# A change to a kernel

A Trainium2 kernel in raw Bass. Each change is traced through the code before it is run; then its result is given, and at the end why.

## The inputs

From the reference program:

~~~python
D_MODEL = 1024
BATCH = 1
SEQ = 1024
DEPTH = 2
A_HEADS = 8
A_HEAD_DIM = 64
A_WIDTH = A_HEADS * A_HEAD_DIM
IDX_HEADS = 8
IDX_DIM = 64
TOPK_MAX = 256
Q_BLOCK = 128
REL_BUCKETS = 32
REL_MAX_DIST = 128
B_HEADS = 4
B_KEY_DIM = 64
B_VAL_DIM = 128
B_KEY_WIDTH = B_HEADS * B_KEY_DIM
B_VAL_WIDTH = B_HEADS * B_VAL_DIM
GATE_RANK = 16
GATE_NORMALIZER = 16.0
GLA_CHUNK = 64
LRU_WIDTH = D_MODEL
LRU_BLOCKS = 4
LRU_BLOCK_DIM = LRU_WIDTH // LRU_BLOCKS
CONV_WIDTH = 4
LRU_C = 8.0
EPS = 1e-6
N_EVEN = (DEPTH + 1) // 2
N_ODD = DEPTH // 2
EVEN_SPLIT_SIZES = (
    A_WIDTH, A_WIDTH, A_WIDTH, A_WIDTH,
    IDX_HEADS * IDX_DIM, IDX_DIM, IDX_HEADS,
    B_KEY_WIDTH, B_KEY_WIDTH, B_VAL_WIDTH,
    B_VAL_WIDTH, GATE_RANK,
)
EVEN_IN = sum(EVEN_SPLIT_SIZES)
MIX_WIDTH_EVEN = A_WIDTH + B_VAL_WIDTH
kernel_name = "hybrid_dsa_gla_rglru_sandwich"
_drawn_inputs = setup_inputs
def setup_inputs(seed: int = 0) -> dict:
    key = jax.random.key(seed)
    ks = jax.random.split(key, 20)
    f32 = jnp.float32
    def nrm(k, shape, scale):
        return jax.random.normal(k, shape, f32) * scale
    u = jax.random.uniform(ks[16], (N_ODD, LRU_WIDTH), f32, 0.9, 0.999)
    a0 = u ** (1.0 / LRU_C)
    return {
        'x': nrm(ks[0], (BATCH, SEQ, D_MODEL), 1.0),
        'rel_bias': nrm(ks[1], (REL_BUCKETS, A_HEADS), 0.2),
        'pre_norm': 1.0 + nrm(ks[2], (DEPTH, D_MODEL), 0.05),
        'post_norm': 1.0 + nrm(ks[3], (DEPTH, D_MODEL), 0.05),
        'even_w_in': nrm(ks[4], (N_EVEN, D_MODEL, EVEN_IN), D_MODEL ** -0.5),
        'even_gate_w2': nrm(ks[5], (N_EVEN, GATE_RANK, B_KEY_WIDTH), GATE_RANK ** -0.5),
        'even_gate_b2': nrm(ks[6], (N_EVEN, B_KEY_WIDTH), 0.1),
        'even_w_out': nrm(ks[7], (N_EVEN, MIX_WIDTH_EVEN, D_MODEL), MIX_WIDTH_EVEN ** -0.5),
        'odd_w_in': nrm(ks[8], (N_ODD, D_MODEL, 2 * LRU_WIDTH), D_MODEL ** -0.5),
        'odd_conv_w': nrm(ks[9], (N_ODD, CONV_WIDTH, LRU_WIDTH), CONV_WIDTH ** -0.5),
        'odd_conv_b': nrm(ks[10], (N_ODD, LRU_WIDTH), 0.02),
        'odd_w_a': nrm(ks[11], (N_ODD, LRU_BLOCKS, LRU_BLOCK_DIM, LRU_BLOCK_DIM), LRU_BLOCK_DIM ** -0.5),
        'odd_b_a': nrm(ks[12], (N_ODD, LRU_WIDTH), 0.02),
        'odd_w_x': nrm(ks[13], (N_ODD, LRU_BLOCKS, LRU_BLOCK_DIM, LRU_BLOCK_DIM), LRU_BLOCK_DIM ** -0.5),
        'odd_b_x': nrm(ks[14], (N_ODD, LRU_WIDTH), 0.02),
        'odd_lambda': jnp.log(a0) - jnp.log1p(-a0),
        'odd_w_out': nrm(ks[15], (N_ODD, LRU_WIDTH, D_MODEL), LRU_WIDTH ** -0.5),
    }
def setup_inputs(seed=0):
    import zlib
    import numpy as np
    out = dict(_drawn_inputs(seed))
    spreads = {}
    factors = {'rel_bias': 3.087, 'odd_b_a': 22.387, 'odd_b_x': 8.0}
    for name, (base, spread) in spreads.items():
        noise = np.random.default_rng([zlib.crc32(name.encode()), seed]).standard_normal(out[name].shape)
        drawn = base * np.exp(spread * noise) if base else spread * noise
        out[name] = __import__('jax').numpy.asarray(drawn.astype(out[name].dtype))
    for name, factor in factors.items():
        out[name] = (out[name] * factor).astype(out[name].dtype)
    return out
~~~

## The kernel

This version passes the check below. Parts that the changes do not touch are left out, as marked.

~~~python
from contextlib import ExitStack, contextmanager
import numpy as np
import concourse.bass as bass
from concourse import mybir
F32 = mybir.dt.float32
F32R = mybir.dt.float32r
BF16 = mybir.dt.bfloat16
I32 = mybir.dt.int32
ALU = mybir.AluOpType
ACT = mybir.ActivationFunctionType
P = 128
T = 1024
D = 1024
NT = T // P
KD = D // P
HALF = 512
A_HEADS, A_DIM = 8, 64
PAIRS = A_HEADS // 2
TOPK = 256
B_HEADS, B_KEY, B_VAL = 4, 64, 128
CHUNK = 64
NCH = T // CHUNK
RANK = 16
BUCKETS, MAX_DIST = 32, 128
NEAR = 2 * P
LRU_BLOCKS = 4
EPS = 1e-6
LRU_C = 8.0
NEG = -3.0e38
AQ, AK, AV, AG = 0, 512, 1024, 1536
IQ, IK, BQ, BV, BG, BLR = 2048, 2560, 2632, 3144, 3656, 4168
IW_BLR_AT = 96
QBS = list(range(TOPK // P, NT))
GROUPS = ([2, 5, 7], [3, 4, 6])
COL = {qb: n for n, qb in enumerate(GROUPS[0] + GROUPS[1])}
BITS = 31
LOGIT_SCALE = (A_DIM ** -0.5, 1.0)
def pieces(w):
    return (1, w) if w <= HALF else (2, w // 2)
class Tally:
    def __init__(self, sem):
        self.sem, self.n = sem, 0
    def __call__(self, ins, by=1):
        ins.then_inc(self.sem, by)
        self.n = self.n + by
        return ins
@contextmanager
def rounds(eng, count, *per_round):
    bases = [t.n for t, _ in per_round]
    with eng.Fori(0, count) as i:
        for (t, step), base in zip(per_round, bases):
            t.n = base + i * step
        yield i
    for (t, step), base in zip(per_round, bases):
        t.n = base + count * step
def build(nc, x, rel_bias, pre_norm, post_norm, even_w_in, even_gate_w2, gate_b2, even_w_out,
          odd_w_in, odd_channels, odd_w_a, odd_w_x, odd_w_out, near_buckets, out):
    ctx = ExitStack()
    KB = 1024
    BASE = 16512
    R0, R1, R2, R3 = BASE, BASE + 64 * KB, BASE + 128 * KB, BASE + 168 * KB
    R4 = R3 + 39424
    def at(name, shape, dt, offset):
        return nc.alloc_sbuf_tensor_at(name, shape, dt, offset=offset)
    def dram(name, shape):
        return nc.dram_tensor(name, shape, F32).ap()
    def sem(name):
        return ctx.enter_context(nc.semaphore(name))
# ... lines 69 to 73 left out
    xc = at("xc", [P, 2, T], F32, R0 + 32 * KB)
    xcH = at("xcH", [P, 2, T], F32R, R0 + 40 * KB)
# ... lines 76 to 108 left out
    def score_of(qb):
        return score[:, sc_off[qb]:sc_off[qb] + (qb + 1) * P]
    def mask_of(qb):
        return mask[:, mk_off[qb]:mk_off[qb] + (qb + 1) * P]
# ... lines 113 to 117 left out
    SM = R1 + 40 * KB + 256
# ... lines 119 to 167 left out
    t_r = at("t_r", [P, T], F32, R3 + 12 * KB)
    t_i = at("t_i", [P, T], F32, R3 + 16 * KB)
    t_a = at("t_a", [P, T], F32, R3 + 20 * KB)
    t_t = at("t_t", [P, T], F32, R3 + 24 * KB)
    silu_g = at("silu_g", [P, 2, T], F32, R0 + 56 * KB)
    xr = at("xr", [P, T + 4], F32, R3 + 28 * KB)
# ... lines 174 to 189 left out
    conv_w = small[:, 68:100].rearrange("p (c j) -> p c j", j=4)
    conv_b, bias_a, bias_x = small[:, 100:108], small[:, 108:116], small[:, 116:124]
    lam, lam_e, lam_p, lam_n = (small[:, 124 + 8 * n:132 + 8 * n] for n in range(4))
    lam_z = small[:, 164:172]
    ps = ctx.enter_context(nc.psum_tensor("ps", [P, 8, HALF], F32))
# ... lines 195 to 200 left out
    def row(a):
        return bass.AP(tensor=a.tensor, offset=a.offset, ap=[[0, P], [1, D]])
    C_BQK, C_BV, C_AG, C_BG, C_AV, C_PAIR, C_WOE, C_ODD, C_WOO = 4, 8, 12, 16, 20, 24, 32, 40, 56
    def dst_slot(c):
        return c % 2 if C_PAIR <= c < C_WOE else c % 4
    Q_IQ, Q_MIX, Q_IW, Q_BQK, Q_BV, Q_AG, Q_BG, Q_GATE, Q_AV, Q_PAIR = 0, 8, 10, 11, 19, 35, 43, 51, 55, 71
    def used_up(c):
        if c < C_BQK:
            return 2 * c + 2
        if c < C_BV:
            return Q_BQK + 2 * (c - C_BQK) + 2
        if c < C_AG:
            return Q_BV + NT * ((c - C_BV) // 2 + 1)
        if c < C_AV:
            return Q_AG + 2 * (c - C_AG) + 2
        return Q_AV + NT * ((c - C_AV) // 2 + 1)
    small_in = sem("small_in")
    x_in = [sem("x_in0"), sem("x_in1")]
    raw_in = [sem("raw_in0"), sem("raw_in1")]
# ... lines 220 to 246 left out
    xr_ready, conv_done, xch_done, xcl_done = sem("xr_ready"), sem("conv_done"), sem("xch_done"), sem("xcl_done")
    odd_full, xr_pad, sgg_done, silu_g_done = sem("odd_full"), sem("xr_pad"), sem("sgg_done"), sem("silu_g_done")
    gate_full, gate_sig, decay_done, tanh_done, ratio_done, mult_done, y_done = (
        sem(n) for n in ("gate_full", "gate_sig", "decay_done", "tanh_done", "ratio_done", "mult_done", "y_done"))
    x2_in, o2_out = [sem("x2_in0"), sem("x2_in1")], [sem("o2_out0"), sem("o2_out1")]
    ys_hi, ys_lo, mix2_full, post2_rms, post2_done, x2_ready = (sem(n) for n in ("ys_hi", "ys_lo", "mix2_full", "post2_rms", "post2_done", "x2_ready"))
    dve_step, act_step, pool_step, pe_step = sem("dve_step"), sem("act_step"), sem("pool_step"), sem("pe_step")
    S_BANK = [2, 4]
    def keys(qb):
        return max(NEAR, (qb + 1) * P)
    UNITS = [(e, qb) for e in range(2) for qb in range(NT)]
# ... lines 258 to 263 left out
    NU, NG = len(UNITS), len(TURNS)
    block = ctx.enter_context(nc.Block())
    @block.sync
    def _(sp):
        def load_raw(c):
            if c >= 2:
                sp.wait_ge(w_lo, c - 1)
            starts = {0: IQ, C_BQK: BQ, C_BV: BV, C_AG: AG, C_BG: BG, C_AV: AV}
            if c < C_PAIR:
                at_col = starts[c // 4 * 4] + c % 4 * P
                src = w_even[:, :, at_col:at_col + P]
            elif c < C_WOE:
                at_col = (AQ, AK)[c % 2] + (c - C_PAIR) // 2 * P
                src = w_even[:, :, at_col:at_col + P]
            elif c < C_ODD or c >= C_WOO:
                k = c - (C_WOE if c < C_ODD else C_WOO)
                w = even_w_out if c < C_ODD else odd_w_out
                sp.dma_start(raw_row[:, c % 2, :], w[0, k * P:(k + 1) * P, :]).then_inc(raw_in[c % 2], 16)
                return
            else:
                n, j = divmod(c - C_ODD, 4)
                at_col = j // 2 * D + (2 * n + j % 2) * P
                src = w_odd[:, :, at_col:at_col + P]
            sp.dma_start(raw[:, c % 2, :, :], src).then_inc(raw_in[c % 2], 16)
        def load_x(t):
            if t >= 2:
                sp.wait_ge(h_ready, t - 1)
            sp.dma_start(xt0[:, t % 2, :], x[0, t * P:(t + 1) * P, :]).then_inc(x_in[t % 2], 16)
# ... lines 292 to 317 left out
        for c in range(C_AG, C_AV):
            for hf in range(2):
                sp.wait_ge(proj_free, Q_AG + 2 * (c - C_AG) + hf + 1)
                sp.dma_start(gate_d[c - C_AG, :, hf * HALF:(hf + 1) * HALF], gst[:, hf, :]).then_inc(gate_out[hf], 16)
            if c + 3 < C_AV + 2:
                load_raw(c + 3)
# ... lines 324 to 331 left out
        for p in range(PAIRS):
# ... lines 333 to 340 left out
            for e in range(2):
# ... lines 342 to 344 left out
                for dst, half in ((qS[0:64, e, :], stH[src, 0, :]), (qS[64:P, e, :], stL[src, 0, :]),
                                  (kSH[0:64, e, :], stH[src, 1, :]), (kSH[64:P, e, :], stH[src, 1, :]),
                                  (kSL[0:64, e, :], stL[src, 1, :]), (kSL[64:P, e, :], stL[src, 1, :])):
                    sp.dma_start(dst.bitcast(F32), half.bitcast(F32)).then_inc(stacked[e], 16)
                if p:
                    sp.wait_ge(near_ready, NU * (p - 1) + NT * (e + 1))
# ... lines 351 to 373 left out
            if t >= 1 and t - 1 < NT:
                u = t - 1
                sp.wait_ge(x1_ready, u + 1)
                sp.dma_start(x1_d[u * P:(u + 1) * P, :], xt1[:, u % 2, :]).then_inc(x1_out[u % 2], 16)
        for e in range(2):
            sp.wait_ge(x1_out[e], 16 * NT // 2)
        sp.wait_ge(h1_ready, NT)
        def load_gates(n):
            for g, w in enumerate((odd_w_a, odd_w_x)):
                sp.dma_start(gw_raw[:, g, :, :], w[0, n].rearrange("(k p) e -> p k e", p=P)).then_inc(gw_in, 16)
        load_gates(0)
        for n in range(LRU_BLOCKS):
            for j in range(4):
                c = C_ODD + 4 * n + j + 2
                load_raw(c)
            if n + 1 < LRU_BLOCKS:
                sp.wait_ge(gw_lo, n + 1)
                load_gates(n + 1)
        sp.wait_ge(y_done, KD + 2)
        sp.dma_start(wpost[:, :], row(post_norm[1])).then_inc(row_in, 16)
        for t in range(2):
            sp.dma_start(xt2[:, t % 2, :], x1_d[t * P:(t + 1) * P, :]).then_inc(x2_in[t % 2], 16)
        for k in range(2, KD):
            load_raw(C_WOO + k)
        for t in range(NT):
            sp.wait_ge(x2_ready, t + 1)
            sp.dma_start(out[0, t * P:(t + 1) * P, :], tmp2[:, t % 2, :]).then_inc(o2_out[t % 2], 16)
            if t + 2 < NT:
                sp.dma_start(xt2[:, t % 2, :], x1_d[(t + 2) * P:(t + 3) * P, :]).then_inc(x2_in[t % 2], 16)
        for e in range(2):
            sp.wait_ge(o2_out[e], 16 * NT // 2)
    @block.gpsimd
    def _(pool):
        def low(c):
            pool.wait_ge(w_hi, c + 1)
            if C_WOE <= c < C_ODD or c >= C_WOO:
                k = c - (C_WOE if c < C_ODD else C_WOO)
                hi, lo = (woH, woL) if c < C_ODD else (w2oH, w2oL)
                pool.tensor_tensor(lo[:, k, :], raw_row[:, c % 2, :], hi[:, k, :].bitcast(F32), ALU.subtract).then_inc(w_lo, 1)
            else:
                s = dst_slot(c)
                pool.tensor_tensor(wL[:, s, :, :], raw[:, c % 2, :, :], wH[:, s, :, :].bitcast(F32), ALU.subtract).then_inc(w_lo, 1)
# ... lines 416 to 475 left out
        def low_pair(c, s):
            pool.wait_ge(w_hi, c + 1)
            pool.tensor_tensor(wL[:, s, :, :], raw[:, s, :, :], wH[:, s, :, :].bitcast(F32), ALU.subtract).then_inc(w_lo, 1)
        def near_bias(p, u):
            e, qb = UNITS[u]
            w = min(NEAR, (qb + 1) * P)
            if u % NT == 0:
                pool.wait_ge(near_in[e], 16 * p + 16)
            pool.wait_ge(s_masked, NU * p + u + 1)
            dst = mask_of(qb)[:, (qb + 1) * P - w:]
            pool.tensor_tensor(dst, nearm[:, qb, NEAR - w:NEAR], near[:, e, NEAR - w:NEAR], ALU.add).then_inc(near_ready, 1)
        with rounds(pool, PAIRS - 1) as p:
            for u in range(NU):
# ... lines 489 to 508 left out
        def low_odd(c, s):
            pool.wait_ge(w_hi, c + 1)
            pool.tensor_tensor(wL[:, s, :, :], raw[:, s % 2, :, :], wH[:, s, :, :].bitcast(F32), ALU.subtract).then_inc(w_lo, 1)
        def low_gates(n):
            pool.wait_ge(gw_hi, n + 1)
            pool.tensor_tensor(gwL[:, :, :, :], gw_raw[:, :, :, :], gwH[:, :, :, :].bitcast(F32), ALU.subtract).then_inc(gw_lo, 1)
        def odd_weights(n, last):
            low_odd(C_ODD + 4 * n + 2, 2)
            low_odd(C_ODD + 4 * n + 3, 3)
            low_gates(n)
            if not last:
                low_odd(C_ODD + 4 * n + 4, 0)
                low_odd(C_ODD + 4 * n + 5, 1)
# ... lines 522 to 533 left out
    def _(act):
        def high(c):
            act.wait_ge(raw_in[c % 2], 16 * (c // 2 + 1))
            if C_WOE <= c < C_ODD or c >= C_WOO:
                k = c - (C_WOE if c < C_ODD else C_WOO)
                if c < C_ODD:
                    act.wait_ge(proj_full, Q_PAIR + 4 * PAIRS)
                else:
                    act.wait_ge(odd_full, 5 + 8 * LRU_BLOCKS)
                act.activation((woH if c < C_ODD else w2oH)[:, k, :], raw_row[:, c % 2, :], ACT.Copy).then_inc(w_hi, 1)
                return
            if 4 <= c < C_PAIR + 2:
                act.wait_ge(proj_full, used_up(c - 4))
            act.activation(wH[:, dst_slot(c), :, :], raw[:, c % 2, :, :], ACT.Copy).then_inc(w_hi, 1)
        steps = Tally(act_step)
        def own(ins):
            steps(ins)
            act.wait_ge(act_step, steps.n)
        def square(t, tile, ss, junk):
            own(act.activation(junk[:, :], tile, ACT.Square, accum_out=ss[:, t:t + 1]))
        def root(t, ss, done):
            act.activation(rms[:, t:t + 1], ss[:, t:t + 1], ACT.Sqrt, bias=epst, scale=1.0 / D).then_inc(done, 1)
# ... lines 556 to 559 left out
        def norm0(t):
            act.wait_ge(x_in[t % 2], 16 * (t // 2 + 1))
            square(t, xt0[:, t % 2, :], ssq, junk0)
            root(t, ssq, rms_ready)
# ... lines 564 to 593 left out
        for hf in range(2):
# ... lines 595 to 650 left out
        for t in range(NT + 1):
            if t < NT:
                act.wait_ge(kn_full, t + 1)
                if t >= 2:
                    act.wait_ge(u_full, 2 * (t - 1))
                act.activation(kn[:, t % 2, :, :], ps[:, t % 2, 0:2 * P].rearrange("p (a n) -> p a n", a=2), ACT.Copy).then_inc(kn_ready, 1)
            if t:
                u = t - 1
# ... lines 659 to 663 left out
                for h in range(B_HEADS):
                    ins = act.activation(gjunk[:, h, :], ps[:, b, h * B_VAL:(h + 1) * B_VAL], ACT.Square,
                                         accum_out=gssq[:, u * B_HEADS + h:u * B_HEADS + h + 1])
                ins.then_inc(o_out, 1)
        act.wait_ge(o_out, NT)
        act.activation(grms, gssq, ACT.Sqrt, bias=epst, scale=1.0 / B_VAL).then_inc(o_out, 1)
        for s in range(2):
            high(C_AV + 2 * s + 2)
            high(C_AV + 2 * s + 3)
            for t in range(NT):
                q = Q_AV + NT * s + t
                act.wait_ge(proj_full, q + 1)
                act.activation(v[:, t, s * NEAR:(s + 1) * NEAR], ps[:, q % 2, 0:NEAR], ACT.Copy).then_inc(proj_free, 1)
        act.wait_ge(par_in, 16)
        own(act.activation(lam_e, lam, ACT.Abs))
        act.activation(lam_e, lam_e, ACT.Exp, scale=-1.0).then_inc(lam_1, 1)
        act.sem_inc(turn_out, 2)
        act.sem_inc(gate_sig, 1)
        def split_pair(f):
            j, hf = divmod(f, 2)
            act.activation(stH[:, j, hf * HALF:(hf + 1) * HALF], ps[:, 0, :], ACT.Copy, scale=LOGIT_SCALE[j]).then_inc(proj_high, 1)
        for f in range(4):
            act.wait_ge(proj_full, Q_PAIR + f + 1)
            split_pair(f)
        def high_pair(c, s, p):
            act.wait_ge(raw_in[s], 16 * (C_PAIR // 2 + p + 2))
            act.wait_ge(proj_full, Q_PAIR + 2 * (c - C_PAIR - 1))
            act.activation(wH[:, s, :, :], raw[:, s, :, :], ACT.Copy).then_inc(w_hi, 1)
        def attention(p, last):
            for u in range(NU + 1):
# ... lines 694 to 712 left out
                if u:
                    for g in per_unit[u - 1]:
                        first, m = TURNS[g]
                        act.wait_ge(turn_full, 3 + NG * p + g + 1)
                        act.wait_ge(pv_done, NG * p + g + 1)
                        act.activation(pT[:, g % 2, 0:m * P], ps[:, (1, 6)[g % 2], 0:m * P], ACT.Copy).then_inc(turn_out, 1)
        with rounds(act, PAIRS - 1) as p:
            attention(p, False)
        attention(PAIRS - 1, True)
        for k in range(KD):
            act.wait_ge(gt_in[k % 2], 16 * (k // 2 + 1))
            if k >= 2:
                act.wait_ge(mix_done, k - 1)
            act.activation(sg[:, k % 2, :], gt[:, k % 2, :], ACT.Sigmoid).then_inc(sig_done, 1)
        high(C_ODD)
        high(C_ODD + 1)
        act.wait_ge(mix_done, KD)
        def split_mix(t):
            if t >= 2:
                act.wait_ge(mix_full, t - 1)
            act.activation(msH[:, t % 2, :, :], mixT[:, :, t * P:(t + 1) * P], ACT.Copy).then_inc(ms_hi, 1)
        split_mix(0)
        split_mix(1)
        for t in range(NT + 1):
            if t < NT:
                b = S_BANK[t % 2]
                act.wait_ge(mix_full, t + 1)
                own(act.activation(junk2[:, :].rearrange("p (b w) -> p b w", b=2), ps[:, b:b + 2, :], ACT.Square, accum_out=ssq[:, t:t + 1]))
                root(t, ssq, post_rms)
                if t + 2 < NT:
                    split_mix(t + 2)
                act.wait_ge(x1_ready, t + 1)
                square(t, xt1[:, t % 2, :], ssq, junk2)
                root(t, ssq, rms1_ready)
            if t:
                u = t - 1
                act.wait_ge(h1_turned, u + 1)
                act.activation(h1H[:, :, u * P:(u + 1) * P], ps[:, 6:8, :].rearrange("p b (k n) -> p (b k) n", n=P),
                               ACT.Copy).then_inc(h1h_done, 1)
        act.wait_ge(xr_pad, 1)
        def high_odd(c, s, n):
            act.wait_ge(odd_full, 3 + 2 * (c - C_ODD - 2))
            act.activation(wH[:, s, :, :], raw[:, s % 2, :, :], ACT.Copy).then_inc(w_hi, 1)
        def odd_block(n, last):
            act.wait_ge(raw_in[0], 16 * (2 * n + C_ODD // 2 + 2))
            high_odd(C_ODD + 4 * n + 2, 2, n)
            act.wait_ge(raw_in[1], 16 * (2 * n + C_ODD // 2 + 2))
            high_odd(C_ODD + 4 * n + 3, 3, n)
            act.wait_ge(gw_in, 32 * n + 32)
            act.wait_ge(gate_full, 1 + 4 * n)
            act.activation(gwH[:, :, :, :], gw_raw[:, :, :, :], ACT.Copy).then_inc(gw_hi, 1)
            for j in range(2):
                for hf in range(2):
                    act.wait_ge(odd_full, 5 + 8 * n + 2 * j + hf + 1)
                    act.wait_ge(conv_done, 1 + 2 * n + j)
                    act.activation(xr[:, 3 + hf * HALF:3 + (hf + 1) * HALF], ps[:, hf, :], ACT.Copy).then_inc(xr_ready, 1)
                act.wait_ge(conv_done, 1 + 2 * n + j + 1)
                act.activation(xcH[:, j, :], xc[:, j, :], ACT.Copy).then_inc(xch_done, 1)
            if not last:
                act.wait_ge(raw_in[0], 16 * (2 * n + C_ODD // 2 + 3))
                high_odd(C_ODD + 4 * n + 4, 0, n)
            for j in range(2):
                act.wait_ge(y_done, 2 * n + j + 1)
                for hf in range(2):
                    act.wait_ge(odd_full, 5 + 8 * n + 4 + 2 * j + hf + 1)
                    act.activation(silu_g[:, j, hf * HALF:(hf + 1) * HALF], ps[:, hf, :], ACT.Sigmoid).then_inc(sgg_done, 1)
                if not last and j == 0:
                    act.wait_ge(raw_in[1], 16 * (2 * n + C_ODD // 2 + 3))
                    high_odd(C_ODD + 4 * n + 5, 1, n)
            for j in range(2):
                J = 2 * n + j
                act.wait_ge(y_done, J + 2)
                for g, dst, bias in ((0, t_r, bias_a), (1, t_i, bias_x)):
                    act.wait_ge(gate_full, 1 + 4 * n + 2 * j + g + 1)
                    b = S_BANK[g]
                    act.activation(dst[:, :].rearrange("p (b w) -> p b w", b=2), ps[:, b:b + 2, :], ACT.Sigmoid,
                                   bias=bias[:, bass.ds(J, 1)]).then_inc(gate_sig, 1)
                act.wait_ge(gate_sig, 1 + 4 * n + 2 * j + 1)
                act.activation(t_a[:, :], t_r[:, :], ACT.Exp, scale=lam_n[:, bass.ds(J, 1)]).then_inc(decay_done, 1)
                act.activation(t_t[:, :], t_r[:, :], ACT.Tanh, scale=lam_p[:, bass.ds(J, 1)]).then_inc(tanh_done, 1)
                act.wait_ge(ratio_done, J + 1)
                act.activation(t_r[:, :], t_t[:, :], ACT.Sqrt).then_inc(mult_done, 1)
        act.wait_ge(lam_3, 1)
        with rounds(act, LRU_BLOCKS - 1) as n:
            odd_block(n, False)
        odd_block(LRU_BLOCKS - 1, True)
        for k in range(KD):
            high(C_WOO + k)
        act.wait_ge(y_done, KD + 2)
        def split_y(t):
            if t >= 2:
                act.wait_ge(mix2_full, t - 1)
            act.activation(ysH[:, t % 2, :, :], y[:, :, t * P:(t + 1) * P], ACT.Copy).then_inc(ys_hi, 1)
        split_y(0)
        split_y(1)
        for t in range(NT):
            b = S_BANK[t % 2]
            act.wait_ge(mix2_full, t + 1)
            own(act.activation(junk3[:, :].rearrange("p (b w) -> p b w", b=2), ps[:, b:b + 2, :], ACT.Square, accum_out=ssq[:, t:t + 1]))
            root(t, ssq, post2_rms)
            if t + 2 < NT:
                split_y(t + 2)
    @block.vector
    def _(dve):
        steps = Tally(dve_step)
        def own(ins):
            steps(ins)
            dve.wait_ge(dve_step, steps.n)
        dve.sem_inc(s_masked, NT)
        dve.sem_inc(out_done, 1)
# ... lines 823 to 846 left out
        for hf in range(2):
# ... lines 848 to 855 left out
        for qb in QBS:
            w = (qb + 1) * P
            for h in range(A_HEADS):
                dve.wait_ge(relu_done, n + 1)
                if h == 0:
                    dve.tensor_scalar(score_of(qb), relu[:, n % 2, 0:w], wq[:, qb, h:h + 1], None, ALU.mult).then_inc(acc_done, 1)
                else:
                    dve.wait_ge(acc_done, n)
                    dve.scalar_tensor_tensor(score_of(qb), relu[:, n % 2, 0:w], wq[:, qb, h:h + 1], score_of(qb),
                                             ALU.mult, ALU.add).then_inc(acc_done, 1)
                n += 1
        dve.wait_ge(diag_done, len(QBS))
# ... lines 868 to 871 left out
        own(dve.tensor_copy(bit_i[:, 0:BITS - 1], bitf[:, 1:BITS]))
        def count(qb, threshold, op, dst):
            j = COL[qb]
            return steps(dve.tensor_scalar(junk1[:, j % 3, 0:(qb + 1) * P], score_of(qb), threshold, None, op, ALU.add,
                                           accum_out=dst[:, j:j + 1]))
        for g in range(2):
            for qb in GROUPS[g]:
                count(qb, 0.0, ALU.is_ge, cnt)
            dve.wait_ge(dve_step, steps.n)
        own(dve.tensor_scalar(rej[:, :], cnt[:, :], float(TOPK), -1.0, ALU.is_lt, ALU.mult))
        own(dve.tensor_scalar(cand[:, :], rej[:, :], 1 << 30, None, ALU.bitwise_xor))
        def settle(g, i, more):
            cols = slice(3 * g, 3 * g + 3)
            own(dve.tensor_scalar(rej[:, cols], cnt[:, cols], float(TOPK), bitf[:, i], ALU.is_lt, ALU.mult))
            if more:
                own(dve.scalar_tensor_tensor(cand[:, cols], cand[:, cols], bit_i[:, i], rej[:, cols],
                                             ALU.bitwise_xor, ALU.bitwise_xor))
            else:
                own(dve.tensor_tensor(cand[:, cols], cand[:, cols], rej[:, cols], ALU.bitwise_xor))
        for g in range(2):
            for qb in GROUPS[g]:
                count(qb, cand_f[:, COL[qb]:COL[qb] + 1], ALU.is_ge, cnt)
            dve.wait_ge(dve_step, steps.n)
        with rounds(dve, BITS - 1, (steps, 10)) as i:
            for g in range(2):
# ... lines 897 to 901 left out
        for g in range(2):
            for qb in GROUPS[g]:
                count(qb, cand_f[:, COL[qb]:COL[qb] + 1], ALU.is_gt, cnt)
            dve.wait_ge(dve_step, steps.n)
        own(dve.tensor_scalar(need[:, :], cnt[:, :], -1.0, float(TOPK), ALU.mult, ALU.add))
        for qb in QBS:
# ... lines 908 to 915 left out
        for hf in range(2):
# ... lines 917 to 932 left out
        for t in range(NT):
# ... lines 934 to 939 left out
            for c in (2 * t, 2 * t + 1):
# ... lines 941 to 947 left out
                for pr in range(2):
                    for e in range(2):
                        rows = slice(64 * e, 64 * e + 64)
                        ins = dve.scalar_tensor_tensor(state[rows, (c + 1) % 4, pr, :], state[rows, c % 4, pr, :],
                                                       decay[rows, pr, c:c + 1],
                                                       ps[rows, 6 + c % 2, pr * 2 * B_VAL + e * B_VAL:pr * 2 * B_VAL + (e + 1) * B_VAL],
                                                       ALU.mult, ALU.add)
                ins.then_inc(st_ready, 1)
        dve.wait_ge(o_out, NT + 1)
        dve.reciprocal(grstd, grms).then_inc(gla_norm, 1)
        dve.wait_ge(lam_1, 1)
        own(dve.tensor_scalar(lam_p, lam_e, 2.0, None, ALU.add))
# ... lines 960 to 969 left out
        own(dve.tensor_scalar(lam_n, lam_p, -LRU_C, None, ALU.mult))
        dve.tensor_scalar(lam_p, lam_p, LRU_C, None, ALU.mult).then_inc(lam_3, 1)
        def low_pair_result(f):
            j, hf = divmod(f, 2)
            cols = slice(hf * HALF, (hf + 1) * HALF)
            dve.scalar_tensor_tensor(stL[:, j, cols], ps[:, 0, :], LOGIT_SCALE[j], stH[:, j, cols].bitcast(F32),
                                     ALU.mult, ALU.subtract).then_inc(proj_free, 1)
# ... lines 977 to 980 left out
        def attention(p, last):
            for u in range(NU + 2):
                s = u % 2
                if u < NU:
# ... lines 985 to 998 left out
                    dve.wait_ge(s_masked, NT + NU * p + u + 1)
                    dve.tensor_scalar(nmx[:, s:s + 1], mx[:, s:s + 1], -1.0, None, ALU.mult).then_inc(max_ready, 1)
                if not last and u >= 5 and u % 4 == 1 and u // 4 - 1 < 4:
                    f = u // 4 - 1
# ... lines 1003 to 1008 left out
                if u >= 2:
# ... lines 1010 to 1012 left out
                    cols = a_nat[:, qb, :].rearrange("p (a e n) -> p a e n", e=2, n=A_DIM)[:, bass.ds(p, 1), e, :]
                    dve.tensor_scalar(cols, ps[:, 7:8, e * A_DIM:(e + 1) * A_DIM], rl[:, r:r + 1], None, ALU.mult).then_inc(out_done, 1)
        with rounds(dve, PAIRS - 1, (steps, NU)) as p:
            attention(p, False)
# ... lines 1017 to 1023 left out
        dve.wait_ge(row_in, 32)
        def after(t, full_rms, xt, tmp, x_in_sems, posts, xs, wait_out=None):
            b = S_BANK[t % 2]
            dve.wait_ge(full_rms, t + 1)
            own(dve.reciprocal(rstd[:, t:t + 1], rms[:, t:t + 1]))
            if wait_out is not None:
                wait_out()
            dve.scalar_tensor_tensor(tmp[:, t % 2, :].rearrange("p (b w) -> p b w", b=2), ps[:, b:b + 2, :], rstd[:, t:t + 1],
                                     wpost[:, :].rearrange("p (b w) -> p b w", b=2), ALU.mult, ALU.mult).then_inc(posts, 1)
            dve.wait_ge(posts, t + 1)
            dve.wait_ge(x_in_sems[t % 2], 16 * (t // 2 + 1))
            dst = xt if wait_out is None else tmp
            dve.tensor_tensor(dst[:, t % 2, :], xt[:, t % 2, :], tmp[:, t % 2, :], ALU.add).then_inc(xs, 1)
        for t in range(NT + 1):
            if t < NT:
                after(t, post_rms, xt1, tmp1, x1_in, post_done, x1_ready)
                dve.wait_ge(rms1_ready, t + 1)
                own(dve.reciprocal(rstd[:, t:t + 1], rms[:, t:t + 1]))
                if t >= 2:
                    dve.wait_ge(h1_turned, t - 1)
                dve.scalar_tensor_tensor(hn1[:, t % 2, :], xt1[:, t % 2, :], rstd[:, t:t + 1], wpre1[:, :],
                                         ALU.mult, ALU.mult).then_inc(h1_ready, 1)
            if t:
                u = t - 1
                dve.wait_ge(h1h_done, u + 1)
                toks = slice(u * P, (u + 1) * P)
                dve.tensor_tensor(h1L[:, :, toks], ps[:, 6:8, :].rearrange("p b (k n) -> p (b k) n", n=P),
                                  h1H[:, :, toks].bitcast(F32), ALU.subtract).then_inc(h1l_done, 1)
        dve.memset(xr[:, 0:3], 0.0).then_inc(xr_pad, 1)
        dve.wait_ge(mix_full, NT)
        with rounds(dve, LRU_BLOCKS, (steps, 2 * 3 + 2 * 5)) as n:
            for j in range(2):
                J = bass.ds(2 * n + j, 1)
                dve.wait_ge(xr_ready, 4 * n + 2 * j + 2)
                own(dve.tensor_scalar(xc[:, j, :], xr[:, 0:T], conv_w[:, J, 0], conv_b[:, J], ALU.mult, ALU.add))
                for i in range(1, 4):
                    ins = dve.scalar_tensor_tensor(xc[:, j, :], xr[:, i:i + T], conv_w[:, J, i], xc[:, j, :], ALU.mult, ALU.add)
                    if i < 3:
                        own(ins)
                    else:
                        ins.then_inc(conv_done, 1)
            for j in range(2):
                dve.wait_ge(xch_done, 2 * n + j + 1)
                dve.wait_ge(gate_full, 1 + 4 * n)
                dve.tensor_tensor(xcL[:, j, :], xc[:, j, :], xcH[:, j, :].bitcast(F32), ALU.subtract).then_inc(xcl_done, 1)
            for j in range(2):
                for hf in range(2):
                    cols = slice(hf * HALF, (hf + 1) * HALF)
                    dve.wait_ge(sgg_done, 4 * n + 2 * j + hf + 1)
                    dve.tensor_tensor(silu_g[:, j, cols], ps[:, hf, :], silu_g[:, j, cols], ALU.mult).then_inc(silu_g_done, 1)
            for j in range(2):
                dve.wait_ge(tanh_done, 2 * n + j + 1)
                own(dve.tensor_scalar(t_r[:, :], t_t[:, :], 1.0, None, ALU.add))
                own(dve.reciprocal(t_r[:, :], t_r[:, :]))
                dve.scalar_tensor_tensor(t_t[:, :], t_t[:, :], 2.0, t_r[:, :], ALU.mult, ALU.mult).then_inc(ratio_done, 1)
                dve.wait_ge(gate_sig, 1 + 4 * n + 2 * j + 2)
                own(dve.tensor_tensor(t_i[:, :], t_i[:, :], xc[:, j, :], ALU.mult))
                dve.wait_ge(mult_done, 2 * n + j + 1)
                own(dve.tensor_tensor(t_i[:, :], t_i[:, :], t_r[:, :], ALU.mult))
                dve.wait_ge(decay_done, 2 * n + j + 1)
                yt = y[:, bass.ds(2 * n + j, 1), :].rearrange("p a n -> p (a n)")
                own(dve.tensor_tensor_scan(yt, t_a[:, :], t_i[:, :], 0.0, ALU.mult, ALU.add))
                dve.tensor_tensor(yt, yt, silu_g[:, j, :], ALU.mult).then_inc(y_done, 1)
        dve.wait_ge(row_in, 48)
        for t in range(NT):
            def stored():
                if t >= 2:
                    dve.wait_ge(o2_out[t % 2], 16 * (t // 2))
            after(t, post2_rms, xt2, tmp2, x2_in, post2_done, x2_ready, stored)
    @block.tensor
    def _(pe):
        steps = Tally(pe_step)
        def own(ins):
            steps(ins)
            pe.wait_ge(pe_step, steps.n)
        def three(dst, lhs, rhs, k, nk):
            (lH, lL), (rH, rL) = lhs, rhs
            pe.matmul(dst, lH, rH, start=k == 0, stop=False)
            pe.matmul(dst, lH, rL, start=False, stop=False)
            return pe.matmul(dst, lL, rH, start=False, stop=k == nk - 1)
        def weights_first(bank, weights, hf, xs=(hH, hL), ks=range(KD)):
            cols = slice(hf * HALF, (hf + 1) * HALF)
            for k in ks:
                last = three(ps[:, bank, :], [w[:, k, :] for w in weights], [h[:, k, cols] for h in xs], k, KD)
            return last
        def column_chunk(c, s, q, parity):
            pe.wait_ge(w_lo, c + 1)
            for hf in range(2):
                pe.wait_ge(proj_free, q + hf - 1)
                weights_first((parity + hf) % 2, (wH[:, s], wL[:, s]), hf).then_inc(proj_full, 1)
# ... lines 1114 to 1116 left out
        pe.wait_ge(w2_in, 48)
        pe.matmul(ps[0:A_HEADS, 7, 0:3 * P], reltab[:, :], nbt[:, :], start=True, stop=True).then_inc(bias_sum, 1)
        pe.wait_ge(const_done, 3)
        def turn_h(t, src, first_bank, full):
            for k in range(KD):
                last = pe.transpose(ps[:, first_bank + k // 4, k % 4 * P:(k % 4 + 1) * P], src[:, t % 2, k * P:(k + 1) * P], ident[:, :])
            last.then_inc(full, 1)
# ... lines 1124 to 1137 left out
        for hf in range(2):
# ... lines 1139 to 1148 left out
        def stacked_product(b, w, q, kh, kl):
            banks, wb = pieces(w)
            for i in range(banks):
                pe.matmul(ps[:, b + i, 0:wb], q, kh[:, i * wb:(i + 1) * wb], start=True, stop=False)
                last = pe.matmul(ps[:, b + i, 0:wb], q, kl[:, i * wb:(i + 1) * wb], start=False, stop=True)
            return last
        n = 0
        for qb in QBS:
            for h in range(A_HEADS):
                if n >= 2:
                    pe.wait_ge(relu_done, n - 1)
                stacked_product(S_BANK[n % 2], (qb + 1) * P, iqS[:, h, qb * P:(qb + 1) * P], ikH, ikL).then_inc(sc_full, 1)
                n += 1
        for c in range(C_BQK, C_BV):
            column_chunk(c, c % 4, Q_BQK + 2 * (c - C_BQK), Q_BQK % 2)
        def tokens_first(s, q0, parity, c0):
            pe.wait_ge(w_lo, c0 + 2)
            for t in range(NT):
                pe.wait_ge(proj_free, q0 + t - 1)
                toks = slice(t * P, (t + 1) * P)
                for k in range(KD):
                    last = three(ps[:, (parity + t) % 2, 0:NEAR], (hH[:, k, toks], hL[:, k, toks]),
                                 (wH[:, 2 * s:2 * s + 2, k, :], wL[:, 2 * s:2 * s + 2, k, :]), k, KD)
                last.then_inc(proj_full, 1)
# ... lines 1173 to 1179 left out
        for pr in range(2):
            for hf in range(2):
                q = Q_GATE + 2 * pr + hf
                pe.wait_ge(proj_free, q - 1)
                pe.matmul(ps[:, q % 2, :], w2[rank_rows, pr, :], iwblr[rank_rows, hf * HALF:(hf + 1) * HALF],
                          start=True, stop=True).then_inc(proj_full, 1)
        pe.wait_ge(proj_free, Q_AV)
        pe.wait_ge(decs_ready, 2)
# ... lines 1188 to 1235 left out
        def pair_part(f, part, c):
            j, hf = divmod(f, 2)
            return weights_first(0, (wH[:, j], wL[:, j]), hf, ks=range(2 * part, 2 * part + 2))
# ... lines 1239 to 1299 left out
        def out_tile(t, s, mh, ml, woh, wol, lo_done, freed, full):
            pe.wait_ge(lo_done, t + 1)
            if freed is not None:
                pe.wait_ge(freed, t - 1)
            for hf in range(2):
                cols = slice(hf * HALF, (hf + 1) * HALF)
                for k in range(KD):
                    last = three(ps[:, S_BANK[s] + hf, :], (mh[:, s, k, :], ml[:, s, k, :]), (woh[:, k, cols], wol[:, k, cols]), k, KD)
            last.then_inc(full, 1)
        def turn_h1(t, s):
            pe.wait_ge(h1_ready, t + 1)
            if not (isinstance(t, int) and t == 0):
                pe.wait_ge(h1l_done, t)
            for k in range(KD):
                last = pe.transpose(ps[:, 6 + k // 4, k % 4 * P:(k % 4 + 1) * P], hn1[:, s, k * P:(k + 1) * P], ident[:, :])
            last.then_inc(h1_turned, 1)
# ... lines 1316 to 1359 left out
_WHOLE = ["x", "rel_bias", "pre_norm", "post_norm", "even_w_in", "even_gate_w2", "even_w_out", "odd_w_in",
          "odd_w_a", "odd_w_x", "odd_w_out"]
def laid_out(inputs):
    arrays = {name: np.ascontiguousarray(inputs[name]) for name in _WHOLE}
    def columns(a):
        a = np.asarray(a)
        return np.moveaxis(a.reshape(*a.shape[:-1], -1, P), (-1, -2), (0, 1)).reshape(P, -1)
    arrays["odd_channels"] = np.ascontiguousarray(np.concatenate(
        [columns(inputs[n][0]) for n in ("odd_conv_w", "odd_conv_b", "odd_b_a", "odd_b_x", "odd_lambda")], axis=1))
    arrays["gate_b2"] = np.ascontiguousarray(columns(inputs["even_gate_b2"][0]))
    arrays["near_buckets"] = near_bucket_table()
    return arrays
# ... lines 1372 to 1384 left out
def kernel(**inputs):
# ... lines 1386 to 1390 left out
    for name, a in arrays.items():
        feeds[f"in_{name}"] = a
        args[name] = nc.dram_tensor(f"in_{name}", a.shape, mybir.dt.from_np(a.dtype), kind="ExternalInput").ap()
    args["out"] = nc.dram_tensor("out_0", (1, T, D), F32, kind="ExternalOutput").ap()
# ... lines 1395 to 1398 left out
~~~

## The check

Each version is built for the chip and then run in the instruction-level simulator with its race detector on. The run must end, and the outputs must be finite and agree with the reference within bounds. A version can fail by a data race, a semaphore race, a deadlock, NaN or inf, wrong values, a read of memory that it has not written, or a refusal by the build. The simulator fills memory that was never written with NaN and refuses most reads of bytes that still belong to an earlier tile. The race detector takes semaphore waits and drains, with what follows from them, as order. Queue order serves between TensorE's matmuls and transposes, except in the row-tile case below; on another engine it does not order a compute instruction's write after an earlier compute instruction's read, whatever the distance. It also counts as data races, when nothing orders them, two engines on one PSUM bank and 32-partition quadrant, reads included; two matmuls from different row tiles of one tiling mode into one bank and quadrant; and two Pool instructions in which different Q7 cores both read or both write the same 16 partitions, the cores being counted from each operand's start partition. A wait on an engine's compute instruction covers its earlier compute instructions. Most reads of SBUF or PSUM bytes last written under another tensor's name are refused, padding included.

## Change 1, to the kernel above

~~~diff
--- before.py
+++ after.py
@@ -753,51 +753,88 @@
         def high_odd(c, s, n):
             act.wait_ge(odd_full, 3 + 2 * (c - C_ODD - 2))
             act.activation(wH[:, s, :, :], raw[:, s % 2, :, :], ACT.Copy).then_inc(w_hi, 1)
-        def odd_block(n, last):
-            act.wait_ge(raw_in[0], 16 * (2 * n + C_ODD // 2 + 2))
-            high_odd(C_ODD + 4 * n + 2, 2, n)
-            act.wait_ge(raw_in[1], 16 * (2 * n + C_ODD // 2 + 2))
-            high_odd(C_ODD + 4 * n + 3, 3, n)
+        def gates_of(n, j):
+            J = 2 * n + j
+            act.wait_ge(y_done, J + 2)
+            for g, dst, bias in ((0, t_r, bias_a), (1, t_i, bias_x)):
+                act.wait_ge(gate_full, 1 + 4 * n + 2 * j + g + 1)
+                b = S_BANK[g]
+                act.activation(dst[:, :].rearrange("p (b w) -> p b w", b=2), ps[:, b:b + 2, :], ACT.Sigmoid,
+                               bias=bias[:, bass.ds(J, 1)]).then_inc(gate_sig, 1)
+            act.wait_ge(gate_sig, 1 + 4 * n + 2 * j + 1)
+            act.activation(t_a[:, :], t_r[:, :], ACT.Exp, scale=lam_n[:, bass.ds(J, 1)]).then_inc(decay_done, 1)
+            act.activation(t_t[:, :], t_r[:, :], ACT.Tanh, scale=lam_p[:, bass.ds(J, 1)]).then_inc(tanh_done, 1)
+        def root_of(n, j):
+            act.wait_ge(ratio_done, 2 * n + j + 1)
+            act.activation(t_r[:, :], t_t[:, :], ACT.Sqrt).then_inc(mult_done, 1)
+        def xr_of(n, j):
+            for hf in range(2):
+                act.wait_ge(odd_full, 5 + 8 * n + 2 * j + hf + 1)
+                act.wait_ge(conv_done, 1 + 2 * n + j)
+                act.activation(xr[:, 3 + hf * HALF:3 + (hf + 1) * HALF], ps[:, hf, :], ACT.Copy).then_inc(xr_ready, 1)
+        def xch_of(n, j):
+            act.wait_ge(gate_full, 1 + 4 * n)
+            act.wait_ge(conv_done, 1 + 2 * n + j + 1)
+            act.activation(xcH[:, j, :], xc[:, j, :], ACT.Copy).then_inc(xch_done, 1)
+        def second_weights(n):
+            for m in (2, 3):
+                act.wait_ge(raw_in[m % 2], 16 * (2 * n + C_ODD // 2 + 2))
+                high_odd(C_ODD + 4 * n + m, m, n)
+        def gate_weights(n):
             act.wait_ge(gw_in, 32 * n + 32)
             act.wait_ge(gate_full, 1 + 4 * n)
             act.activation(gwH[:, :, :, :], gw_raw[:, :, :, :], ACT.Copy).then_inc(gw_hi, 1)
+        def next_weights(n, j):
+            act.wait_ge(raw_in[j], 16 * (2 * n + C_ODD // 2 + 3))
+            high_odd(C_ODD + 4 * n + 4 + j, j, n)
+        def silu_of(n, j):
+            act.wait_ge(y_done, 2 * n + j + 1)
+            for hf in range(2):
+                act.wait_ge(odd_full, 5 + 8 * n + 4 + 2 * j + hf + 1)
+                act.activation(silu_g[:, j, hf * HALF:(hf + 1) * HALF], ps[:, hf, :], ACT.Sigmoid).then_inc(sgg_done, 1)
+        def ahead(n, next_weights):
+            second_weights(n + 1)
+            gates_of(n, 0)
+            xr_of(n + 1, 0)
+            root_of(n, 0)
+            gates_of(n, 1)
+            xch_of(n + 1, 0)
+            xr_of(n + 1, 1)
+            root_of(n, 1)
+            gate_weights(n + 1)
+            xch_of(n + 1, 1)
             for j in range(2):
-                for hf in range(2):
-                    act.wait_ge(odd_full, 5 + 8 * n + 2 * j + hf + 1)
-                    act.wait_ge(conv_done, 1 + 2 * n + j)
-                    act.activation(xr[:, 3 + hf * HALF:3 + (hf + 1) * HALF], ps[:, hf, :], ACT.Copy).then_inc(xr_ready, 1)
-                act.wait_ge(conv_done, 1 + 2 * n + j + 1)
-                act.activation(xcH[:, j, :], xc[:, j, :], ACT.Copy).then_inc(xch_done, 1)
-            if not last:
-                act.wait_ge(raw_in[0], 16 * (2 * n + C_ODD // 2 + 3))
-                high_odd(C_ODD + 4 * n + 4, 0, n)
-            for j in range(2):
-                act.wait_ge(y_done, 2 * n + j + 1)
-                for hf in range(2):
-                    act.wait_ge(odd_full, 5 + 8 * n + 4 + 2 * j + hf + 1)
-                    act.activation(silu_g[:, j, hf * HALF:(hf + 1) * HALF], ps[:, hf, :], ACT.Sigmoid).then_inc(sgg_done, 1)
-                if not last and j == 0:
-                    act.wait_ge(raw_in[1], 16 * (2 * n + C_ODD // 2 + 3))
-                    high_odd(C_ODD + 4 * n + 5, 1, n)
-            for j in range(2):
-                J = 2 * n + j
-                act.wait_ge(y_done, J + 2)
-                for g, dst, bias in ((0, t_r, bias_a), (1, t_i, bias_x)):
-                    act.wait_ge(gate_full, 1 + 4 * n + 2 * j + g + 1)
-                    b = S_BANK[g]
-                    act.activation(dst[:, :].rearrange("p (b w) -> p b w", b=2), ps[:, b:b + 2, :], ACT.Sigmoid,
-                                   bias=bias[:, bass.ds(J, 1)]).then_inc(gate_sig, 1)
-                act.wait_ge(gate_sig, 1 + 4 * n + 2 * j + 1)
-                act.activation(t_a[:, :], t_r[:, :], ACT.Exp, scale=lam_n[:, bass.ds(J, 1)]).then_inc(decay_done, 1)
-                act.activation(t_t[:, :], t_r[:, :], ACT.Tanh, scale=lam_p[:, bass.ds(J, 1)]).then_inc(tanh_done, 1)
-                act.wait_ge(ratio_done, J + 1)
-                act.activation(t_r[:, :], t_t[:, :], ACT.Sqrt).then_inc(mult_done, 1)
+                if next_weights:
+                    next_weights(n + 1, j)
+                silu_of(n + 1, j)
         act.wait_ge(lam_3, 1)
-        with rounds(act, LRU_BLOCKS - 1) as n:
-            odd_block(n, False)
-        odd_block(LRU_BLOCKS - 1, True)
-        for k in range(KD):
+        second_weights(0)
+        xr_of(0, 0)
+        gate_weights(0)
+        xch_of(0, 0)
+        xr_of(0, 1)
+        xch_of(0, 1)
+        next_weights(0, 0)
+        silu_of(0, 0)
+        next_weights(0, 1)
+        silu_of(0, 1)
+        for_weights = LRU_BLOCKS - 2
+        with rounds(act, for_weights) as n:
+            ahead(n, next_weights)
+        ahead(for_weights, None)
+        n = LRU_BLOCKS - 1
+        for k in range(2):
             high(C_WOO + k)
+        gates_of(n, 0)
+        high(C_WOO + 2)
+        root_of(n, 0)
+        high(C_WOO + 3)
+        gates_of(n, 1)
+        high(C_WOO + 4)
+        high(C_WOO + 5)
+        root_of(n, 1)
+        high(C_WOO + 6)
+        high(C_WOO + 7)
         act.wait_ge(y_done, KD + 2)
         def split_y(t):
             if t >= 2:
@@ -1051,39 +1088,47 @@
                                   h1H[:, :, toks].bitcast(F32), ALU.subtract).then_inc(h1l_done, 1)
         dve.memset(xr[:, 0:3], 0.0).then_inc(xr_pad, 1)
         dve.wait_ge(mix_full, NT)
-        with rounds(dve, LRU_BLOCKS, (steps, 2 * 3 + 2 * 5)) as n:
-            for j in range(2):
-                J = bass.ds(2 * n + j, 1)
-                dve.wait_ge(xr_ready, 4 * n + 2 * j + 2)
-                own(dve.tensor_scalar(xc[:, j, :], xr[:, 0:T], conv_w[:, J, 0], conv_b[:, J], ALU.mult, ALU.add))
-                for i in range(1, 4):
-                    ins = dve.scalar_tensor_tensor(xc[:, j, :], xr[:, i:i + T], conv_w[:, J, i], xc[:, j, :], ALU.mult, ALU.add)
-                    if i < 3:
-                        own(ins)
-                    else:
-                        ins.then_inc(conv_done, 1)
+        def convolve(n, j):
+            J = bass.ds(2 * n + j, 1)
+            dve.wait_ge(xr_ready, 4 * n + 2 * j + 2)
+            own(dve.tensor_scalar(xc[:, j, :], xr[:, 0:T], conv_w[:, J, 0], conv_b[:, J], ALU.mult, ALU.add))
+            for i in range(1, 4):
+                ins = dve.scalar_tensor_tensor(xc[:, j, :], xr[:, i:i + T], conv_w[:, J, i], xc[:, j, :], ALU.mult, ALU.add)
+                if i < 3:
+                    own(ins)
+                else:
+                    ins.then_inc(conv_done, 1)
+        def split_and_silu(n):
             for j in range(2):
                 dve.wait_ge(xch_done, 2 * n + j + 1)
-                dve.wait_ge(gate_full, 1 + 4 * n)
                 dve.tensor_tensor(xcL[:, j, :], xc[:, j, :], xcH[:, j, :].bitcast(F32), ALU.subtract).then_inc(xcl_done, 1)
             for j in range(2):
                 for hf in range(2):
                     cols = slice(hf * HALF, (hf + 1) * HALF)
                     dve.wait_ge(sgg_done, 4 * n + 2 * j + hf + 1)
                     dve.tensor_tensor(silu_g[:, j, cols], ps[:, hf, :], silu_g[:, j, cols], ALU.mult).then_inc(silu_g_done, 1)
+        def recur(n, j):
+            dve.wait_ge(tanh_done, 2 * n + j + 1)
+            own(dve.tensor_tensor(t_r[:, :], t_a[:, :], t_a[:, :], ALU.mult))
+            dve.scalar_tensor_tensor(t_t[:, :], t_r[:, :], 1.0, t_t[:, :], ALU.add, ALU.mult).then_inc(ratio_done, 1)
+            dve.wait_ge(gate_sig, 1 + 4 * n + 2 * j + 2)
+            own(dve.tensor_tensor(t_i[:, :], t_i[:, :], xc[:, j, :], ALU.mult))
+            dve.wait_ge(mult_done, 2 * n + j + 1)
+            own(dve.tensor_tensor(t_i[:, :], t_i[:, :], t_r[:, :], ALU.mult))
+            dve.wait_ge(decay_done, 2 * n + j + 1)
+            yt = y[:, bass.ds(2 * n + j, 1), :].rearrange("p a n -> p (a n)")
+            own(dve.tensor_tensor_scan(yt, t_a[:, :], t_i[:, :], 0.0, ALU.mult, ALU.add))
+            dve.tensor_tensor(yt, yt, silu_g[:, j, :], ALU.mult).then_inc(y_done, 1)
+        for j in range(2):
+            convolve(0, j)
+        split_and_silu(0)
+        with rounds(dve, LRU_BLOCKS - 1, (steps, 2 * 2 + 2 * 4)) as n:
             for j in range(2):
-                dve.wait_ge(tanh_done, 2 * n + j + 1)
-                own(dve.tensor_scalar(t_r[:, :], t_t[:, :], 1.0, None, ALU.add))
-                own(dve.reciprocal(t_r[:, :], t_r[:, :]))
-                dve.scalar_tensor_tensor(t_t[:, :], t_t[:, :], 2.0, t_r[:, :], ALU.mult, ALU.mult).then_inc(ratio_done, 1)
-                dve.wait_ge(gate_sig, 1 + 4 * n + 2 * j + 2)
-                own(dve.tensor_tensor(t_i[:, :], t_i[:, :], xc[:, j, :], ALU.mult))
-                dve.wait_ge(mult_done, 2 * n + j + 1)
-                own(dve.tensor_tensor(t_i[:, :], t_i[:, :], t_r[:, :], ALU.mult))
-                dve.wait_ge(decay_done, 2 * n + j + 1)
-                yt = y[:, bass.ds(2 * n + j, 1), :].rearrange("p a n -> p (a n)")
-                own(dve.tensor_tensor_scan(yt, t_a[:, :], t_i[:, :], 0.0, ALU.mult, ALU.add))
-                dve.tensor_tensor(yt, yt, silu_g[:, j, :], ALU.mult).then_inc(y_done, 1)
+                recur(n, j)
+                convolve(n + 1, j)
+            split_and_silu(n + 1)
+        for j in range(2):
+            recur(LRU_BLOCKS - 1, j)
         dve.wait_ge(row_in, 48)
         for t in range(NT):
             def stored():
~~~

### Trace

1. The hunks, in order.
- Scalar engine: `odd_block` is split into `gates_of`, `root_of`, `xr_of`, `xch_of`, `second_weights`, `gate_weights`, `next_weights` and `silu_of`. These touch t_r, t_i, t_a, t_t, xr, xcH, silu_g, wH, gwH and PSUM banks 0 to 5.
- Scalar loop: a prologue for block 0, `ahead(n, ...)` for n = 0, 1 in a loop and n = 2 unrolled, then a tail mixing block 3's gates with `high(C_WOO + k)` (raw_row, w2oH, raw_in, w_hi).
- Vector engine: `convolve`, `split_and_silu` and `recur` are separated. The `gate_full` wait before xcL moves to `xch_of`.
- Vector arithmetic: the ratio comes from t_a squared instead of a reciprocal.
- Vector loop: block 0's convolution runs ahead, then three rounds declared as `(steps, 2 * 2 + 2 * 4)`, then two `recur` calls.
- The sync, gpsimd and tensor programs are unchanged.

2. Is the new ratio the same number? With z = lam_p·r, t_a = e^-z and t_t = tanh z. The old value 2t/(1+t) equals 1 - e^-2z. The new value (e^-2z + 1)·tanh z also equals 1 - e^-2z. `tanh_done` is incremented after the Exp and the Tanh, and a wait on it covers both. So t_a is ready, and both scalar reads of t_r precede the new vector write to t_r. All operands are F32 tiles in SBUF, and two SBUF inputs starting at partition 0 are legal on the vector engine. The arithmetic closes.

3. Does moving the `gate_full` wait uncover xcL? `xch_of(n, j)` waits `gate_full >= 1 + 4 * n` and then increments `xch_done`. The vector engine waits `xch_done >= 2n+j+1` before writing xcL. The earlier gate matmuls are therefore ordered through the scalar engine.

4. Are buffers reused too early?
- xr: `xr_of(1, 0)` waits `conv_done >= 3`, which is both block 0 convolutions after the preset 1.
- xc: `convolve(1, 0)` follows `recur(0, 0)`, whose xc read goes through `own`. xcH's read of xc is ordered by the earlier `xch_done` wait.
- silu_g: the final wait `KD + 2` with eight `recur` increments implies a y_done base of 2. `silu_of(1, 0)` waits for 3, which is the end of `recur(0, 0)`, the last reader of half 0. `silu_of(1, 1)` waits for 4.
- t_r, t_i: `gates_of(0, 1)` waits `y_done >= 3`, again the end of `recur(0, 0)`.
The xc closing depends on the vector engine's own waits being exact.

5. Does the weight order still match gpsimd? Scalar order is C_ODD+2, +3, gates 0, +4, +5, then +6, +7, gates 1, +8, +9. gpsimd lowers +2, +3, gates 0, +4, +5 and so on, the same order. `second_weights(1)` waits `odd_full >= 11` for slot 2, which block 0's last use of slot 2 gives (10 and 11). `next_weights(2, 1)` reaches C_ODD+13, and the unrolled n = 2 passes None, so columns C_ODD+14 and +15 are the last. This agrees. The tensor engine's odd-block loop is left out, so its exact order is not judged.

6. Does the declared step count match the body? `rounds` sets `t.n = base + i * step` at entry and checks nothing.
- `convolve`: one `own` on `tensor_scalar`, then `own` for i = 1 and i = 2. That is 3.
- `recur`: `own` on t_a·t_a, t_i·xc, t_i·t_r and the scan. That is 4.
- One round runs both for j = 0 and 1: 2·(4 + 3) = 14.
The declared step is 2·2 + 2·4 = 12. The passing code's 2·3 + 2·5 = 16 agrees with its own body (3 and 5), so the constant is meant as a count. Here the convolution's share is declared as 2 while three `own` calls remain.

7. What does the shortfall do? Let B be the count on entering the loop, after the prologue's six convolution steps.
- Round 0: waits B+1 to B+14, all exact.
- Round 1: the earlier waits leave the semaphore at B+14, but `t.n` starts at B+12. `own(dve.tensor_tensor(t_r[:, :], t_a[:, :], t_a[:, :], ALU.mult))` raises it to B+15 on completion and waits only for B+13. That wait is already met. The next line, `dve.scalar_tensor_tensor(t_t[:, :], t_r[:, :], 1.0, t_t[:, :], ...)`, reads t_r with no wait in between.
- Same round, `convolve`: each `own` wait trails by two, so xc's chain of read-modify-writes is also unordered.
- Round 2: the waits trail by four. After the loop `t.n` is B+36 against a real B+42.
The Trainium skill's Vector engine page says that the drain between vector operations does not make a same-engine read-after-write safe. The check's detector wants a wait or an explicit drain. The t_r write and read are an unordered pair on every schedule.

8. Is that a semaphore race instead? All dve_step increments shown come from one engine's own queue. The fault is a threshold already passed, so what is left unordered is the memory access.

9. Does the scalar tail progress? `high(C_WOO + 2)` sits before `root_of(3, 0)` and waits `raw_in[0] >= 16 * ((C_WOO + 2) // 2 + 1)`. Sync loads C_WOO and C_WOO+1 in its block loop (c = C_ODD+16 and +17). For k from 2 on it first executes `sp.wait_ge(y_done, KD + 2)`. Reaching 10 needs `recur(3, 0)` and `recur(3, 1)`, and `recur(3, 0)` waits `mult_done >= 7`, which comes from `root_of(3, 0)`. That instruction is behind `high(C_WOO + 2)` on the scalar queue. This is a cycle: scalar waits on sync, sync on vector, vector on scalar. Nothing in the diff moves the sync wait, so this stops the run in block 3.

10. Which is met first? Two certain faults stand. The under-counted step bites at the first `recur` of vector round 1, in block 1. The cycle bites only in block 3's tail, after rounds 1 and 2 have run. The unordered read of t_r is thus executed well before the queues stall. The forecast is a data race on the vector engine's t_r, with the deadlock second, and it would be the reported failure only if the detector's findings waited for the run to end.

Verdict before the run: it fails with a data race (chance of passing: 2 in 100).

### Result

The version failed with a data race.

~~~text
RaceCondition: Single-core race (core 0)
READ(t_r_136) without proper synchronization with prior op WRITE(t_r_136) which is DVE instruction #981, but this READ is only synchronized with DVE instructions through #978.
Prior Instruction I-3756 : DVE TensorTensor wait:S[tanh_done]>=R[DVE_tmp_3753] out=[dt.float32@t_r_136_set:[[1024, 128], [1, 1024]]] in=[dt.float32@t_a_138_set:[[1024, 128], [1, 1024]], dt.float32@t_a_138_set:[[1024, 128], [1, 1024]]] op=AluOpType.mult  update:S[dve_step]++1
Current Instruction I-3762 : DVE TensorScalarPtr wait:S[dve_step]>=R[DVE_tmp_3759] out=[dt.float32@t_t_139_set:[[1024, 128], [1, 1024]]] in=[dt.float32@t_r_136_set:[[1024, 128], [1, 1024]], 1, dt.float32@t_t_139_set:[[1024, 128], [1, 1024]]] op0=AluOpType.add reverse0=False op1=AluOpType.mult reverse1=False apply_transpose=False is_tensor_scalar_addr=False is_scalar_tensor_tensor=True is_tensor_tensor_scan=False negate_second_output=False  update:S[ratio_done]++1
~~~

## Trying a fix

Steps 6 and 7 found it: write I-3756 (#981) in `recur` increments `dve_step`, but reader I-3762 is synchronized only through #978, because each round declares 12 steps for 14 `own` calls. The patch declares 2·3 + 2·4. Step 9's cycle is mended too, by moving sync's remaining weight loads before its `y_done` wait.

~~~diff
--- before.py
+++ after.py
@@ -390,10 +390,10 @@
                 sp.wait_ge(gw_lo, n + 1)
                 load_gates(n + 1)
+        for k in range(2, KD):
+            load_raw(C_WOO + k)
         sp.wait_ge(y_done, KD + 2)
         sp.dma_start(wpost[:, :], row(post_norm[1])).then_inc(row_in, 16)
         for t in range(2):
             sp.dma_start(xt2[:, t % 2, :], x1_d[t * P:(t + 1) * P, :]).then_inc(x2_in[t % 2], 16)
-        for k in range(2, KD):
-            load_raw(C_WOO + k)
         for t in range(NT):
             sp.wait_ge(x2_ready, t + 1)
@@ -1123,5 +1123,5 @@
             convolve(0, j)
         split_and_silu(0)
-        with rounds(dve, LRU_BLOCKS - 1, (steps, 2 * 2 + 2 * 4)) as n:
+        with rounds(dve, LRU_BLOCKS - 1, (steps, 2 * 3 + 2 * 4)) as n:
             for j in range(2):
                 recur(n, j)
~~~

With 14 declared steps every `own` wait is exact in all three rounds. The moved loads wait only for `w_lo`, which guards the two `raw_row` slots, so `root_of(3, 0)` no longer depends on its own result. The `wpost` and `xt2` loads keep their `y_done` wait. The risk lies in left-out lines: a Pool wait before the last `low` calls, the tensor engine's block order, or `w2oH` and `w2oL` sharing bytes still in use. These are likely harmless. Chance of passing: 80 in 100.

The patched version passed the check.

The pass confirms the count and a tail that runs to its end; the hang itself was never seen, and no run took either hunk alone, so neither is proven apart. The patched version was not run on a chip. It cures the fault and adds no wait; it gives up no part of the change. The remarks on left-out lines were guesses, and the pass shows no failure from them.

## Why change 1 failed

The deciding rule is in the code: a wait on `dve_step` covers a write only if its threshold reaches the count that the write's own increment brings, and `rounds` takes the declared step unchecked. Before the change, `2 * 3 + 2 * 5` matched its body, so each such wait was exact.

The second rule is that a queue must not wait for data whose load is issued behind a wait for that queue's later work. Before the change every `high(C_WOO + k)` came after the last Sqrt, so sync's `y_done` wait was harmless.

The Trainium skill's Vector engine page says the drain does not make a same-engine read-after-write safe, but its measured cases are a per-partition scalar and a tile's tail. Whether this full-width read returns stale data on a chip is not settled.

The trace in hindsight. Steps 6 and 7 decided it, and they hold: 14 steps against 12 declared. The message does not name the round; round 0 is exact, so a later one is certain and round 1 likely.

Step 9's cycle also stands in the printed code. The race report stopped the failing version earlier, so the hang was not run. The patched version does not have it, because its `load_raw(C_WOO + k)` loop comes before the `y_done` wait.

Step 4 infers starting values of 2 for `y_done` and 1 for `conv_done`, whose presets are left out; step 5 leaves the tensor loop unjudged.

To carry over. When a loop body with hand-declared semaphore steps per round is rearranged, recount every incrementing call in the new body, helpers included, and follow the second round's waits. When work moves ahead on one queue, check that the DMA feeding it is not issued behind a wait that needs that work's own result or anything queued after it.
